# A change to a kernel

A Trainium2 kernel in raw Bass. Each change is traced through the code before it is run; then its result is given, and at the end why.

## The inputs

From the reference program:

~~~python
D_MODEL = 1024
BATCH = 1
SEQ = 512
DEPTH = 2
DEC_BATCH = 8
DEC_SEQ = 1
PAST_LEN = 2048
PAGE_SIZE = 128
N_META = 16
N_MIXERS = 2
N_ATTN_LAYERS = (DEPTH + 1) // 2
N_SSD_LAYERS = DEPTH // 2
N_HEADS = 16
HEAD_DIM = D_MODEL // N_HEADS
N_KV_HEADS = 4
N_IDX_HEADS = 8
IDX_DIM = 64
TOPK_MAX = 256
Q_BLOCK = 128
Q_DIM = N_HEADS * HEAD_DIM
KV_DIM = N_KV_HEADS * HEAD_DIM
QI_DIM = N_IDX_HEADS * IDX_DIM
ATTN_IN_DIM = Q_DIM + 2 * KV_DIM + QI_DIM + IDX_DIM + N_IDX_HEADS
D_INNER = 2 * D_MODEL
SSD_HEAD_DIM = 64
SSD_HEADS = D_INNER // SSD_HEAD_DIM
SSD_GROUPS = 4
HEADS_PER_GROUP = SSD_HEADS // SSD_GROUPS
D_STATE = 128
CONV_W = 4
CONV_DIM = D_INNER + 2 * SSD_GROUPS * D_STATE
SSD_IN_DIM = D_INNER + CONV_DIM + SSD_HEADS
CHUNK = 128
FFN_HIDDEN = 2816
EPS = 1e-6
kernel_name = 'dsa_ssd_macaron_meta_hybrid_step'
~~~

## The kernel

This version passes the check below. Parts that the changes do not touch are left out, as marked.

~~~python
from contextlib import ExitStack
import numpy as np
import concourse.bass as bass
from concourse import mybir
F32 = mybir.dt.float32
F32R = mybir.dt.float32r
BF16 = mybir.dt.bfloat16
I32 = mybir.dt.int32
U32 = mybir.dt.uint32
ALU = mybir.AluOpType
ACT = mybir.ActivationFunctionType
AX = mybir.AxisListType
ds = bass.ds
P = 128
D = 1024
DT = D // P
META, SEQ, S = 16, 512, 8
T = META + SEQ
N = T + S
H = N // 2
# ... lines 21 to 23 left out
NH, NKV, REP, HD = 16, 4, 4, 64
# ... lines 25 to 34 left out
DI = 2048
ZT, XT, BT, CT = 16, 16, 4, 4
CVT = XT + BT + CT
SH, SG = 32, 4
# ... lines 39 to 42 left out
BLK = 16
CREDIT = 2
NORM_AT = 6
SECTIONS = []
# ... lines 47 to 49 left out
    for g, kt in enumerate(GROUPS):
# ... lines 51 to 60 left out
BASE = {name: base for name, base, _ in SECTIONS}
COUNT = {name: count for name, _, count in SECTIONS}
# ... lines 63 to 67 left out
        self.eng, self.sem, self.n, self.at = eng, sem, 0, 0
    def link(self, ins):
        ins.then_inc(self.sem, 1)
        self.n += 1
        self.eng.wait_ge(self.sem, self.n + self.at)
# ... lines 73 to 79 left out
        self.at = i * per
# ... lines 81 to 84 left out
        self.at = 0
def build(nc, I, O, upto=99):
    ctx = ExitStack()
    def sb(name, shape, dt=F32, where=None):
        return (where or ctx).enter_context(nc.sbuf_tensor(name, shape, dt))
    def sem(name):
        return ctx.enter_context(nc.semaphore(name))
    acc = ctx.enter_context(nc.psum_tensor("acc", [P, 8, 512], F32))
    xT = sb("xT", [P, DT, N])
    raw = sb("raw", [P, 2, BLK * P])
    wh, wl = sb("wh", [P, 2, BLK * P], F32R), sb("wl", [P, 2, BLK * P], F32R)
    scr = sb("scr", [P, 4, N])
    silu_a, hid = scr[:, 0:2], scr[:, 2:4]
    sq, ssum, rstd = sb("sq", [P, N]), sb("ssum", [P, N]), sb("rstd", [P, N])
# ... lines 99 to 105 left out
    w_loaded = [sem("w_loaded0"), sem("w_loaded1")]
    wh_ready, wl_ready = sem("wh_ready"), sem("wl_ready")
    chunk_done = sem("chunk_done")
    epilogue_done = sem("epilogue_done")
# ... lines 110 to 112 left out
    ssum_ready, norm_sum_done, std_ready = sem("ssum_ready"), sem("norm_sum_done"), sem("std_ready")
    x_squared, sq_ready = sem("x_squared"), sem("sq_ready")
    xh_ready, xl_ready = sem("xh_ready"), sem("xl_ready")
    gate_in_ready, hid_ready = sem("gate_in_ready"), sem("hid_ready")
    dve_chain, pool_chain, act_chain = sem("dve_chain"), sem("pool_chain"), sem("act_chain")
    out_done = sem("out_done")
    ident, negm = sb("ident", [P, P]), sb("negm", [P, P])
# ... lines 120 to 137 left out
    xh, xl = sb("xh", [P, DT, N], F32R, x_ctx), sb("xl", [P, DT, N], F32R, x_ctx)
# ... lines 139 to 181 left out
    ssd_ctx = ExitStack()
    zT = sb("zT", [P, ZT, N], F32, ssd_ctx)
    xbc = sb("xbc", [P, CVT, N], F32, ssd_ctx)
    convw, convb = sb("convw", [P, CVT, 4], F32, ssd_ctx), sb("convb", [P, CVT], F32, ssd_ctx)
    window = sb("window", [P, CVT, S, 4], F32, ssd_ctx)
    tail = sb("tail", [P, CVT, 3], F32, ssd_ctx)
    featp = sb("featp", [P, 2, XT], F32, ssd_ctx)
    headp = sb("headp", [P, 2, SH], F32, ssd_ctx)
# ... lines 190 to 195 stand in the diff
    y_ctx.close()
    x_ctx.close()
    scan_ctx = ExitStack()
    hst = sb("hst", [P, SH, HD], F32, scan_ctx)
    xr, xd = sb("xr", [P, SH, HD], F32, scan_ctx), sb("xd", [P, SH, HD], F32, scan_ctx)
# ... lines 201 to 210 stand in the diff
    def halves(ap):
        return ap.rearrange("p (h n) -> p h n", h=2)
    def pair(slot, t=0, lo=0):
        return acc[:, slot * 4 + 2 * t:slot * 4 + 2 * t + 2, 0:(N - lo) // 2]
    def kept_from(section):
        return META if section in ("in30", "in31", "out30", "out31", "ssd_out") else 0
    def half_of(lo, h):
        return slice(lo + h * ((N - lo) // 2), lo + (h + 1) * ((N - lo) // 2))
    def chunks(eng, count, body, chain=None, per=0):
        if count // 2:
            with eng.Fori(0, count // 2) as i:
                if chain:
                    chain.loop(i, 2 * per)
                for u in range(2):
                    body(i * 2, u)
                if chain:
                    chain.end(count // 2)
        if count % 2:
            if chain:
                chain.loop(0, per)
            body(0, count - 1)
            if chain:
                chain.end(1)
    def sp_stream(sp, section, source, width, start=0, beside=None, between=None):
        base, count = BASE[section], COUNT[section]
        def load(i, u, wait=True):
            slot = (base + u) % 2
            if wait:
                sp.wait_ge(wl_ready, i + (base + u - 1))
            src = source[ds(i + (start + u), 1)].rearrange("a p c -> p (a c)")
            sp.dma_start(raw[:, slot, 0:width], src).then_inc(w_loaded[slot], 16)
        if base == 0:
            with sp.Fori(1, count // 2) as i:
                for u in range(2):
                    load(i * 2, u)
                beside(i - 1)
        elif beside:
            with sp.Fori(0, count // 2) as i:
                for u in range(2):
                    load(i * 2, u)
                beside(i)
        elif between:
            load(0, 0)
            load(0, 1)
            between()
            with sp.Fori(1, count // 2) as i:
                for u in range(2):
                    load(i * 2, u)
            if count % 2:
                load(0, count - 1)
        else:
            chunks(sp, count, load)
    def act_round(act, base, i, u):
        n, slot = base + u, (base + u) % 2
        act.wait_ge(chunk_done, i + (n + 1))
        act.wait_ge(w_loaded[slot], 8 * i + 16 * (n // 2 + 1))
        nc.scalar.activation(wh[:, slot], raw[:, slot], ACT.Copy).then_inc(wh_ready, 1)
# ... lines 268 to 274 left out
        base, gb = BASE[f"in{f}{g}"], GBASE[f, g]
# ... lines 276 to 289 left out
        base, count = BASE[section], COUNT[section]
# ... lines 291 to 298 left out
        base, count = BASE[section], COUNT[section]
# ... lines 300 to 307 left out
        n, slot = base + u, (base + u) % 2
# ... lines 309 to 319 left out
        base, gb = BASE[f"in{f}{g}"], GBASE[f, g]
# ... lines 321 to 341 left out
        base, count = BASE[section], COUNT[section]
# ... lines 343 to 351 left out
    def dve_residual(dve, section, scale, tiles=1, ahead=True):
        base, count = BASE[section], COUNT[section]
# ... lines 354 to 374 left out
    def dve_normed_out(dve, chain, section, dst, k, count, first=0, tiles=2):
        base = BASE[section] + first
# ... lines 377 to 403 left out
    def pool_sumsq(pool, chain, k, section, tiles=1):
# ... lines 405 to 416 left out
    def pool_rests(pool, base, count):
        pool.wait_ge(wl_ready, base)
        def body(i, u):
            n, slot = base + u, (base + u) % 2
            pool.wait_ge(wh_ready, i + (n + 1))
            nc.gpsimd.tensor_tensor(wl[:, slot], raw[:, slot], wh[:, slot].bitcast(F32),
                                    ALU.subtract).then_inc(wl_ready, 1)
        chunks(pool, count, body)
    def pool_ffn_in(pool, chain, f, g):
        base, gb, count = BASE[f"in{f}{g}"], GBASE[f, g], COUNT[f"in{f}{g}"]
# ... lines 427 to 436 left out
        first = [BASE["in00"], BASE["attn_in"], BASE["in10"], BASE["in20"], BASE["ssd_in"], BASE["in30"]][k]
# ... lines 438 to 441 left out
        slot, first = norm_slot(k)
# ... lines 443 to 453 left out
    def pe_pairs(pe, section, ready, first=0, count=None, tiles=2, norm=None):
        base = BASE[section] + first
        lo = META if section == "ssd_in" and first == 13 else kept_from(section)
        def body(i, u, norm=None):
            n, slot = base + u, (base + u) % 2
            pe.wait_ge(epilogue_done, i + (n + 1))
            pe.wait_ge(wl_ready, i + (n + 1))
            for kt in range(DT):
                if norm is not None and kt == (NORM_AT if norm else NORM_AT + 1):
                    pe_norm(pe, norm)
                ready(kt)
                for t in range(tiles):
                    c = (kt * 2 + t) * P
                    for w, x in ((wh, xh), (wh, xl), (wl, xh)):
                        for h in range(2):
                            mm = nc.tensor.matmul(acc[:, slot * 4 + 2 * t + h, 0:(N - lo) // 2], w[:, slot, c:c + P],
                                                  x[:, kt, half_of(lo, h)],
                                                  start=(kt == 0 and w is wh and x is xh),
                                                  stop=(kt == DT - 1 and w is wl))
            mm.then_inc(chunk_done, 1)
        count = COUNT[section] if count is None else count
        if norm is None:
            chunks(pe, count, body)
            return
        body(0, 0, norm)
        pe.wait_ge(std_ready, norm + 1)
        body(0, 1)
        with pe.Fori(1, count // 2) as i:
            for u in range(2):
                body(i * 2, u)
    def pe_singles(pe, section, kts, rh, rl, ready):
        base, lo = BASE[section], kept_from(section)
# ... lines 486 to 531 left out
    dve_side = sem("dve_side")
# ... lines 533 to 541 left out
    SKEYS = NPG + 1
# ... lines 543 to 588 left out
        for c, first, m in VBLOCKS:
# ... lines 590 to 596 left out
        mm = nc.tensor.matmul(acc[:, 7, 64:96], swap[:], hT[:, QI0:QI0 + QIT, T:N], start=True, stop=True)
# ... lines 598 to 607 left out
        mm = nc.tensor.matmul(acc[:, 7, 128:192], ones[0:S, :], wsel[:].rearrange("p s h -> p (s h)"), start=True, stop=True)
# ... lines 609 to 1239 left out
    conv_ready, conv_used = sem("conv_ready"), sem("conv_used")
    params_loaded, dt_turned, dt_ready = sem("params_loaded"), sem("dt_turned"), sem("dt_ready")
    dt_e, dt_x = sem("dt_e"), sem("dt_x")
    cum_done, cum_read, decay_ready = sem("cum_done"), sem("cum_read"), sem("decay_ready")
    xturned, xr_ready, xd_ready = sem("xturned"), sem("xr_ready"), sem("xd_ready")
    cb_done, cb_ready = sem("cb_done"), sem("cb_ready")
    ab_done, ec_ready, cs_ready = sem("ab_done"), sem("ec_ready"), sem("cs_ready")
    arg_ready, e_ready, m_ready = sem("arg_ready"), sem("e_ready"), sem("m_ready")
    y_done, st_done, y_read, h_ready = sem("y_done"), sem("st_done"), sem("y_read"), sem("h_ready")
# ... lines 1249 to 1254 stand in the diff
    yn_ready, yh_ready, yl_ready = sem("yn_ready"), sem("yh_ready"), sem("yl_ready")
    SSD_STORES = 3
    CONVS = 2 * 12
    BX, BC = XT, XT + BT
    scrf = scr[:].rearrange("p a n -> p (a n)")
# ... lines 1260 to 1267 stand in the diff
        k = NORM["ssd"]
        def params():
            sp.wait_ge(epilogue_done, BASE["ssd_in"] + CREDIT)
            for dst, name in ((convw, "conv_w"), (convb, "conv_b"), (window, "state_conv"), (featp, "feature_params")):
                sp.dma_start(dst[:].rearrange({2: "p a -> p a", 3: "p a b -> p (a b)", 4: "p a b c -> p (a b c)"}[len(dst.shape)]),
# ... lines 1273 to 1305 stand in the diff
        def normed(kt):
# ... lines 1307 to 1330 stand in the diff
                    h = 4 * b + i
                    mm = nc.tensor.matmul(acc[:, 6 + b % 2, i * m:(i + 1) * m], dA[0:m, c, h:h + 1].broadcast_to([m, P]),
# ... lines 1333 to 1337 left out
            def y(b):
# ... lines 1339 to 1344 left out
                for i in range(4):
                    h = 4 * b + i
                    rows = slice((h % 2) * HD, (h % 2) * HD + HD)
# ... lines 1348 to 1361 left out
            for b in range(9):
                if b < 8:
                    if b % 2 == 0:
                        if b >= 4:
                            pe.wait_ge(cb_ready, SG * c + b // 2 - 1)
                        cb(b // 2)
                    ab(b)
                if b >= 1:
                    y(b - 1)
                    if b % 2 == 0:
# ... lines 1372 to 1397 stand in the diff
                mm = nc.tensor.matmul(acc[:, (g % 2) * 2 + h, 0:(N - META) // 2], ones[:], ssum[:, half_of(META, h)],
                                      start=True, stop=True)
            mm.then_inc(gsum_done, 1)
        pe.wait_ge(gstd, SG)
        pe_singles(pe, "ssd_out", XT, lambda kt: yh[:, kt], lambda kt: yl[:, kt], lambda kt: pe.wait_ge(yl_ready, kt + 1))
    def act_ssd(act):
        base = BASE["ssd_in"]
        def conv_tail(i, u):
# ... lines 1406 to 1408 left out
            nc.scalar.copy(tail[:, tiles, :], stage[:, :, T:T + 3]).then_inc(tail_kept, 1)
        def conv_silu(i, u):
            for t in range(2):
                tile = ds(i * 2 + (2 * u + t), 1)
                nc.scalar.activation(xbc[:, tile, 0:T].rearrange("p a n -> p (a n)"), conv[:, t], ACT.Silu,
                                     bias=convb[:, tile]).then_inc(conv_used, 1)
        def conv_chunk(i, u, first=False):
# ... lines 1416 to 1430 stand in the diff
            for u in range(2):
                conv_chunk(i * 2, u)
# ... lines 1433 to 1451 stand in the diff
            nc.scalar.activation(decay[0:m], decay[0:m], ACT.Exp).then_inc(decay_ready, 1)
            for b in range(8):
# ... lines 1454 to 1457 left out
                src = acc[:, 6 + b % 2, 0:4 * m].rearrange("p (i l) -> p i l", i=4)
                if c:
# ... lines 1460 to 1467 stand in the diff
                act.wait_ge(gated, n + 1)
                if n >= 1:
                    act.wait_ge(gsum_step, n)
                nc.scalar.activation(sq[:, META:N], xbc[:, n, META:N], ACT.Square).then_inc(gsq, 1)
            act.wait_ge(gsum_done, g + 1)
            if g:
                act.wait_ge(yn_ready, GAIN * g)
            nc.scalar.activation(halves(rstd[:, META:N]), acc[:, (g % 2) * 2:(g % 2) * 2 + 2, 0:(N - META) // 2], ACT.Sqrt, bias=epsc[:, 0:1],
                                 scale=SG / DI).then_inc(gstd, 1)
            for t in range(GAIN):
# ... lines 1478 to 1485 stand in the diff
        base = BASE["ssd_in"]
        k = NORM["ssd"]
        dve.wait_ge(g_ready, GBASE[2, 1] + GROUPS[1] + CREDIT)
        nc.vector.memset(stage[:, :, 0:3], 0.0).then_inc(conv_ready, CREDIT)
        nc.vector.memset(credit[:, 3:4], 0.0).then_inc(conv_used, CREDIT)
        nc.vector.memset(credit[:, 2:3], 0.0).then_inc(tail_kept, 1)
        dve.wait_ge(conv_ready, 2)
        def conv_chunk(i, u, first=False):
            n, slot = base + u, (base + u) % 2
# ... lines 1495 to 1501 stand in the diff
            for t in range(2):
                nc.vector.tensor_tensor(halves(stage[:, t, 3:3 + N]), pair(slot, t), halves(rstd[:]), ALU.mult
                                        ).then_inc(epilogue_done if t else dve_side, 1)
            dve.wait_ge(epilogue_done, i + (n + 1 + CREDIT))
# ... lines 1506 to 1517 left out
        with dve.Fori(1, 6) as i:
            chain.loop(i, 12)
            chain.at = (i - 1) * 12
# ... lines 1521 to 1569 stand in the diff
                dve.wait_ge(xd_ready, c)
            nc.vector.tensor_copy(cum[0:m, 0], acc[0:m, 5, 0:SH]).then_inc(dve_side, 1)
            chain.link(nc.vector.tensor_copy(cum[:, 1], acc[:, 5, SH:2 * SH]))
            nc.vector.tensor_tensor(decay[0:m], cum[0:m, 1], cum[0:m, 0], ALU.subtract).then_inc(cum_read, 1)
            dve.wait_ge(xturned, c + 1)
            nc.vector.tensor_tensor(xr[0:m], acc[0:m, 0:4, :].rearrange("p b (h d) -> p (b h) d", d=HD),
                                    dtok[0:m, c].unsqueeze(2).broadcast_to([m, SH, HD]), ALU.mult).then_inc(xr_ready, 1)
# ... lines 1577 to 1579 left out
            def arg(b):
# ... lines 1581 to 1584 left out
                for i in range(4):
                    h = 4 * b + i
                    ins = nc.vector.tensor_scalar(Et[0:m, b % 2, i, 0:m], acc[0:m, 6 + b % 2, i * m:(i + 1) * m],
# ... lines 1588 to 1602 left out
            def outputs(g):
# ... lines 1604 to 1615 left out
                else:
# ... lines 1617 to 1619 left out
                    nc.vector.tensor_tensor(hg, hg, st, ALU.add).then_inc(h_ready, 1)
            for b in range(10):
# ... lines 1622 to 1624 left out
                    arg(b)
                if 1 <= b <= 8:
# ... lines 1627 to 1660 stand in the diff
                y = xbc[:, t, META:N]
                nc.vector.tensor_tensor(y, y, zT[:, t, META:N], ALU.mult).then_inc(gated, 1)
        gate(0)
        for g in range(SG):
# ... lines 1665 to 1667 left out
            chain.link(nc.vector.reciprocal(rstd[:, META:N], rstd[:, META:N]))
            for t in range(g * GAIN, (g + 1) * GAIN):
                y = xbc[:, t, META:N]
# ... lines 1671 to 1679 stand in the diff
            if c:
                pool.wait_ge(st_done, SG * c)
            nc.gpsimd.tensor_tensor(xd[0:m], xr[0:m], decay[0:m].unsqueeze(2).broadcast_to([m, SH, HD]), ALU.mult
                                    ).then_inc(xd_ready, 1)
            if c:
                for b in range(8):
                    pool.wait_ge(ec_ready, 8 * (c - 1) + b + 1)
# ... lines 1687 to 1699 stand in the diff
                pool.wait_ge(gsq, n + 1)
                if t == 0:
                    if g:
                        pool.wait_ge(gsum_done, g)
                    else:
                        pool.wait_ge(norm_sum_done, NORM["ssd"] + 1)
                    ins = nc.gpsimd.tensor_copy(ssum[:, META:N], sq[:, META:N])
# ... lines 1707 to 1712 left out
            for t in range(GAIN):
                n = g * GAIN + t
                pool.wait_ge(yh_ready, n + 1)
                nc.gpsimd.tensor_tensor(yl[:, n, META:N], xbc[:, n, META:N], yh[:, n, META:N].bitcast(F32), ALU.subtract
                                        ).then_inc(yl_ready, 1)
    tail_kept = sem("tail_kept")
# ... lines 1719 to 1725 stand in the diff
    def last(f):
# ... lines 1727 to 1815 left out
        chain = Chain(dve, dve_chain)
# ... lines 1817 to 1849 left out
        chain = Chain(pool, pool_chain)
# ... lines 1851 to 1905 left out
    rest = heads[:, D:]
    cols = np.concatenate([q, rest, np.zeros((D, 18 * P - D - rest.shape[1]), np.float32)], axis=1)
# ... lines 1908 to 1924 left out
    z, xbc, dt = w[:, :DI], w[:, DI:DI + CVT * P], w[:, DI + CVT * P:]
# ... lines 1926 to 1945 left out
    hp = r["hT"].reshape(P, SH, HD).transpose(1, 2, 0).reshape(1, 1, SH, HD, P)
    hs = r["hs"].transpose(0, 2, 1, 3).reshape(1, S, SH, HD, P)
# ... lines 1948 to 1957 left out
    ins = {k[3:]: nc.dram_tensor(k, v.shape, mybir.dt.from_np(v.dtype), kind="ExternalInput").ap() for k, v in arrays.items()}
# ... lines 1959 to 1962 left out
~~~

## The check

Each version is built for the chip and then run in the instruction-level simulator with its race detector on. The run must end, and the outputs must be finite and agree with the reference within bounds. A version can fail by a data race, a semaphore race, a deadlock, NaN or inf, wrong values, a read of memory that it has not written, or a refusal by the build. The simulator fills memory that was never written with NaN and refuses most reads of bytes that still belong to an earlier tile.

## Change 1, to the kernel above

~~~diff
--- before.py
+++ after.py
@@ -190,6 +190,7 @@
     dtok, dA = sb("dtok", [P, 5, SH], F32, ssd_ctx), sb("dA", [P, 5, SH], F32, ssd_ctx)
     decay, cum = sb("decay", [P, SH], F32, ssd_ctx), sb("cum", [P, 2, SH], F32, ssd_ctx)
     cdecay = sb("cdecay", [P, SH], F32, ssd_ctx)
+    dt_zero, headT = sb("dt_zero", [P, 5 * SH], F32, ssd_ctx), sb("headT", [SH, 2], F32, ssd_ctx)
     ssd_ctx.close()
     y_ctx = ExitStack()
     yl = sb("yl", [P, XT, N], F32R, y_ctx)
@@ -201,10 +202,6 @@
     Et = sb("Et", [P, 2, 4, P], F32, scan_ctx)
     Ct = sb("Ct", [P, 2, 4, P], F32, scan_ctx)
     scan_ctx.close()
-    step_ctx = ExitStack()
-    hs = sb("hs", [P, 2, XT, P], F32, step_ctx)
-    hp = sb("hp", [P, 2, XT, P], F32, step_ctx)
-    step_ctx.close()
     yh_ctx = ExitStack()
     yh = sb("yh", [P, XT, N], F32R, yh_ctx)
     yh_ctx.close()
@@ -1249,6 +1246,9 @@
     ssd_out_done, sx_done, sx_ready = sem("ssd_out_done"), sem("sx_done"), sem("sx_ready")
     hs_loaded = [sem("hs_loaded0"), sem("hs_loaded1")]
     bc_done, bx_ready, hs_decayed, hs_ready = sem("bc_done"), sem("bx_ready"), sem("hs_decayed"), sem("hs_ready")
+    sd_x, sd_e = sem("sd_x"), sem("sd_e")
+    x_away, x_back = sem("x_away"), sem("x_back")
+    gz_done, gz_read = sem("gz_done"), sem("gz_read")
     hc_ready = sem("hc_ready")
     hs_stored = [sem("hs_stored0"), sem("hs_stored1")]
     gated, gsq, gsum_ready, gsum_done, gstd = sem("gated"), sem("gsq"), sem("gsum_ready"), sem("gsum_done"), sem("gstd")
@@ -1260,8 +1260,11 @@
     half_scr = scrf.rearrange("p (u n) -> p u n", u=2)
     stage, conv = half_scr[:, :, 0:3 + N], half_scr[:, :, 3 + N:3 + N + T]
     Btok, CBm = scrf[:, 0:512], scrf[:, 512:768].rearrange("p (a l) -> p a l", a=2)
-    dtx, dax = (scrf[:, 768 + 128 * a:896 + 128 * a].rearrange("p (t s) -> p t s", s=S) for a in range(2))
-    ysam = scrf[:, 1024:1152].rearrange("p (t s) -> p t s", s=S)
+    dtx, dax, ysam = (ssum[:, 128 * a:128 * (a + 1)].rearrange("p (t s) -> p t s", s=S) for a in range(3))
+    hs = xT[:].rearrange("p t n -> p (t n)")[:, 0:2 * XT * P].rearrange("p (u t n) -> p u t n", u=2, t=XT)
+    x_kept = O["yT"].rearrange("(t p) n -> p t n", p=P)
+    hp = scrf[:, 0:XT * P].rearrange("p (u t n) -> p u t n", u=2, t=XT // 2)
+    sdt = cum[0:SH].rearrange("p a h -> p (a h)")
     SCHUNKS = [(c, min(P, T - c * P)) for c in range(5)]
     GAIN, GEXP = XT // SG, SH // SG
     def sp_ssd(sp):
@@ -1273,33 +1276,54 @@
                              I[name]).then_inc(params_loaded, 16)
             sp.dma_start(headp[:].rearrange("p a b -> p (a b)"), I["head_params"].partition_broadcast(P).rearrange(
                 "p a b -> p (a b)")).then_inc(params_loaded, 16)
-        sp_stream(sp, "ssd_in", I["w_ssd_in"], BLK * P, between=params)
-        base = BASE["ssd_out"]
-        for u in range(2):
-            sp.wait_ge(wl_ready, base + u - 1)
-            sp.dma_start(raw[:, (base + u) % 2], I["w_ssd_out"][u]).then_inc(w_loaded[(base + u) % 2], 16)
-        sp.wait_ge(conv_used, CREDIT + CONVS + 1)
-        sp.dma_start(O["conv_prompt"], tail[:].rearrange("p a b -> p (a b)")).then_inc(ssd_out_done, 16)
-        sp.dma_start(O["conv_sample"], window[:].rearrange("p a b c -> p (a b c)")).then_inc(ssd_out_done, 16)
+            for a in range(2):
+                sp.dma_start(headT[:, a:a + 1], I["head_params"].rearrange("o (a h) -> a h o", a=2)[a]).then_inc(params_loaded, 16)
+        def weights(n):
+            at, source = BASE["ssd_in"] + n, I["w_ssd_in"][n] if n < 21 else I["w_ssd_out"][n - 21]
+            sp.wait_ge(wl_ready, at - 1)
+            sp.dma_start(raw[:, at % 2], source).then_inc(w_loaded[at % 2], 16)
+        def load_state(s):
+            if s >= 2:
+                sp.wait_ge(hc_ready, 2 * (s - 1))
+                sp.wait_ge(hs_stored[s % 2], 16 * (s // 2))
+            sp.dma_start(hs[:, s % 2], I["state_ssm"][s]).then_inc(hs_loaded[s % 2], 16)
+        weights(0)
+        weights(1)
+        params()
+        sp.dma_start(x_kept, xT[:]).then_inc(x_away, 16)
+        with sp.Fori(1, 6) as i:
+            for u in range(2):
+                at = BASE["ssd_in"] + u
+                sp.wait_ge(wl_ready, i * 2 + (at - 1))
+                sp.dma_start(raw[:, at % 2], I["w_ssd_in"][ds(i * 2 + u, 1)].rearrange("a p c -> p (a c)")
+                             ).then_inc(w_loaded[at % 2], 16)
+        weights(12)
+        sp.wait_ge(x_away, 16)
+        sp.wait_ge(norm_sum_done, k + 1)
+        sp.wait_ge(xl_ready, DT * (k + 1))
+        load_state(0)
+        load_state(1)
+        for b in range(12):
+            if b < 10:
+                weights(13 + b)
+            if 2 <= b - 3 < S:
+                load_state(b - 3)
+            if 0 <= b - 4 < S:
+                store_state(sp, b - 4)
+            if b == 4:
+                sp.wait_ge(conv_used, CREDIT + CONVS + 1)
+                sp.dma_start(O["conv_prompt"], tail[:].rearrange("p a b -> p (a b)")).then_inc(ssd_out_done, 16)
+                sp.dma_start(O["conv_sample"], window[:].rearrange("p a b c -> p (a b c)")).then_inc(ssd_out_done, 16)
+        for e in range(2):
+            sp.wait_ge(hs_stored[e], 16 * S // 2)
+        sp.wait_ge(hc_ready, 2 * S)
+        sp.dma_start(xT[:], x_kept).then_inc(x_back, 16)
         sp.wait_ge(h_ready, SG * 5)
         sp.dma_start(O["hT"], hst[:].rearrange("p h d -> p (h d)")).then_inc(ssd_out_done, 16)
-        sp.wait_ge(y_read, SG * 5)
-        sp.wait_ge(ssd_out_done, 48)
-        for s in range(S):
-            if s >= 2:
-                sp.wait_ge(hc_ready, s - 1)
-                sp.wait_ge(hs_stored[s % 2], 16 * (s // 2))
-            sp.dma_start(hs[:, s % 2], I["state_ssm"][s]).then_inc(hs_loaded[s % 2], 16)
-            if s >= 1:
-                store_state(sp, s - 1)
-        store_state(sp, S - 1)
-        for e in range(2):
-            sp.wait_ge(hs_stored[e], 16 * S // 2)
-        for u in range(2, COUNT["ssd_out"]):
-            sp.wait_ge(wl_ready, base + u - 1)
-            sp.dma_start(raw[:, (base + u) % 2], I["w_ssd_out"][u]).then_inc(w_loaded[(base + u) % 2], 16)
+        for n in range(23, 21 + COUNT["ssd_out"]):
+            weights(n)
     def store_state(sp, s):
-        sp.wait_ge(hs_ready, s + 1)
+        sp.wait_ge(hs_ready, 2 * (s + 1))
         sp.dma_start(O["hs"][s], hs[:, s % 2]).then_inc(hs_stored[s % 2], 16)
     def pe_ssd(pe):
         k = NORM["ssd"]
@@ -1307,24 +1331,75 @@
             pe.wait_ge(xl_ready, DT * k + kt + 1)
         pe_pairs(pe, "ssd_in", normed, 0, 12, norm=k)
         pe_pairs(pe, "ssd_in", normed, 12, 1, 1)
-        pe_pairs(pe, "ssd_in", normed, 13, 8)
+        def gate_tile(b, t):
+            n = BASE["ssd_in"] + 13 + b
+            slot = n % 2
+            if t == 0:
+                pe.wait_ge(wl_ready, n + 1)
+                pe.wait_ge(gz_read, b) if b else pe.wait_ge(epilogue_done, n - 1 + CREDIT)
+            elif b:
+                pe.wait_ge(epilogue_done, n + CREDIT)
+            for kt in range(DT):
+                c = (kt * 2 + t) * P
+                for w, x in ((wh, xh), (wh, xl), (wl, xh)):
+                    for h in range(2):
+                        mm = nc.tensor.matmul(acc[:, 2 * t + h, 0:(N - META) // 2], w[:, slot, c:c + P],
+                                              x[:, kt, half_of(META, h)], start=(kt == 0 and w is wh and x is xh),
+                                              stop=(kt == DT - 1 and w is wl))
+            mm.then_inc(chunk_done if t else gz_done, 1)
+        def turn_dt():
+            pe.wait_ge(epilogue_done, BASE["ssd_in"] + 13 + CREDIT)
+            for c, m in SCHUNKS:
+                m = m + S if c == 4 else m
+                mm = nc.tensor.transpose(acc[0:m, 5, c * SH:(c + 1) * SH], sq[0:SH, c * P:c * P + m], ident[0:SH, 0:SH])
+            mm.then_inc(dt_turned, 1)
+        def spread_dt():
+            pe.wait_ge(sx_ready, 1)
+            for h in range(SH):
+                rows = slice((h % 2) * HD, (h % 2) * HD + HD)
+                mm = nc.tensor.matmul(acc[rows, 4, h // 2 * 2 * S:(h // 2 + 1) * 2 * S], ident[0:SH, h:h + 1].broadcast_to([SH, HD]),
+                                      sdt[:, 0:2 * S], start=True, stop=True)
+            mm.then_inc(sx_done, 1)
+        def spread_bc(s):
+            if s == 0:
+                pe.wait_ge(conv_used, CREDIT + CONVS + 1)
+            if s == 1:
+                pe.wait_ge(sx_ready, 2)
+                pe.wait_ge(dt_x, 1)
+            if s >= 2:
+                pe.wait_ge(hc_ready, 2 * (s - 1))
+            for a, first in enumerate((BX, BC)):
+                for g in range(SG):
+                    mm = nc.tensor.matmul(acc[:, 6 - 2 * (s % 2) + a, g * P:(g + 1) * P],
+                                          xbc[:, first + g, T + s:T + s + 1].broadcast_to([P, P]), ident[:],
+                                          start=True, stop=True)
+            mm.then_inc(bc_done, 1)
+        for b in range(8):
+            gate_tile(b, 0)
+            if b == 0:
+                turn_dt()
+            gate_tile(b, 1)
+            if b == 0:
+                spread_dt()
+            spread_bc(b)
+        pe.wait_ge(dt_ready, 1)
+        pe.wait_ge(gz_read, 8)
         pe.wait_ge(epilogue_done, BASE["ssd_out"] + CREDIT)
         for c, m in SCHUNKS:
-            m = m + S if c == 4 else m
-            mm = nc.tensor.transpose(acc[0:m, 7, c * SH:(c + 1) * SH], sq[0:SH, c * P:c * P + m], ident[0:SH, 0:SH])
-        mm.then_inc(dt_turned, 1)
-        pe.wait_ge(dt_ready, 1)
-        pe.wait_ge(conv_used, CREDIT + CONVS + 1)
-        for c, m in SCHUNKS:
             cols = slice(c * P, c * P + m)
+            def turn_x(first, last):
+                for t in range(first, last):
+                    mm = nc.tensor.transpose(acc[0:m, t // 4, (t % 4) * P:(t % 4 + 1) * P], xbc[:, t, cols], ident[:])
+                return mm
             if c:
                 pe.wait_ge(y_read, SG * c)
                 pe.wait_ge(h_ready, SG * c)
+            else:
+                turn_x(0, XT)
+                pe.wait_ge(hc_ready, 2 * S)
             nc.tensor.matmul(acc[0:m, 5, 0:SH], upto1[0:m, 0:m], dA[0:m, c, :], start=True, stop=True)
             nc.tensor.matmul(acc[:, 5, SH:2 * SH], ones[0:m, :], dA[0:m, c, :], start=True, stop=True).then_inc(cum_done, 1)
-            for t in range(XT + BT):
-                mm = nc.tensor.transpose(acc[0:m, t // 4, (t % 4) * P:(t % 4 + 1) * P], xbc[:, t, cols], ident[:])
-            mm.then_inc(xturned, 1)
+            turn_x(0 if c else XT, XT + BT).then_inc(xturned, 1)
             def ab(b):
                 pe.wait_ge(arg_ready, 8 * c + b - 1) if 8 * c + b >= 2 else None
                 for i in range(4):
@@ -1372,26 +1447,8 @@
                         state(b // 2 - 1)
         pe.wait_ge(y_read, SG * 5)
         pe.wait_ge(h_ready, SG * 5)
-        pe.wait_ge(sx_ready, 1)
-        for h in range(SH):
-            rows = slice((h % 2) * HD, (h % 2) * HD + HD)
-            for a, src in enumerate((dtok[0:24, 4, h:h + 1], decay[0:24, h:h + 1])):
-                mm = nc.tensor.matmul(acc[rows, a, h // 2 * S:(h // 2 + 1) * S], src.broadcast_to([24, HD]),
-                                      ident[0:24, 16:24], start=True, stop=True)
-        mm.then_inc(sx_done, 1)
-        for s in range(S):
-            if s >= 2:
-                pe.wait_ge(hc_ready, s - 1)
-            for a, first in enumerate((BX, BC)):
-                for g in range(SG):
-                    mm = nc.tensor.matmul(acc[:, 2 + 2 * a + s % 2, g * P:(g + 1) * P],
-                                          xbc[:, first + g, T + s:T + s + 1].broadcast_to([P, P]), ident[:],
-                                          start=True, stop=True)
-            mm.then_inc(bc_done, 1)
         for g in range(SG):
             pe.wait_ge(gsum_ready, g + 1)
-            if g == 0:
-                pe.wait_ge(hc_ready, S)
             if g >= 2:
                 pe.wait_ge(gstd, g - 1)
             for h in range(2):
@@ -1416,15 +1473,19 @@
             act_round(act, base + 1, i, u)
             if first:
                 act_std(act, NORM["ssd"])
-                act.wait_ge(params_loaded, 16 * 5)
+                act.wait_ge(params_loaded, 16 * 7)
             else:
                 conv_tail(i, u - 1)
                 conv_silu(i, u - 1)
-        def gate_chunk(i, u):
-            act_round(act, base + 14, i, u)
-            act.wait_ge(epilogue_done, i + (base + 13 + u + 1 + CREDIT))
-            z = zT[:, ds(i * 2 + 2 * u, 2), META:N]
+        def gate_silu(b):
+            act.wait_ge(epilogue_done, base + 13 + b + 1 + CREDIT)
+            z = zT[:, 2 * b:2 * b + 2, META:N]
             nc.scalar.activation(z, z, ACT.Silu).then_inc(act_chain, 1)
+        def decayed_state(s):
+            act.wait_ge(hs_loaded[s % 2], 16 * (s // 2 + 1))
+            for t in range(XT):
+                ins = nc.scalar.activation(hs[:, s % 2, t], hs[:, s % 2, t], ACT.Copy, scale=dax[:, t, s:s + 1])
+                ins.then_inc(hs_decayed if t % 8 == 7 else act_chain, 1)
         conv_chunk(0, 0, True)
         conv_chunk(0, 1)
         with act.Fori(1, 6) as i:
@@ -1433,19 +1494,30 @@
         act_round(act, base + 13, 0, 0)
         conv_tail(0, 11)
         conv_silu(0, 11)
-        gate_chunk(0, 0)
+        act_round(act, base + 14, 0, 0)
+        act.wait_ge(sd_x, 1)
+        nc.scalar.activation(sdt[:, 24:32], sdt[:, 16:24], ACT.Exp, scale=-1.0).then_inc(sd_e, 1)
+        nc.scalar.activation(headT[:, 1:2], headT[:, 1:2], ACT.Exp).then_inc(sd_e, 1)
         act.wait_ge(conv_ready, CREDIT + CONVS + 1)
         nc.scalar.activation(xbc[:, :, T:N], sconv, ACT.Silu).then_inc(conv_used, 1)
-        gate_chunk(0, 1)
-        with act.Fori(1, 4) as i:
-            for u in range(2):
-                gate_chunk(i * 2, u)
-        e, u1 = dtmp[:, 1], dtmp[:, 2]
-        act.wait_ge(dt_x, 1)
-        nc.scalar.activation(e, dtmp[:, 0], ACT.Exp, scale=-1.0).then_inc(dt_e, 1)
-        act.wait_ge(dt_x, 2)
-        nc.scalar.activation(dtmp[:, 3], u1, ACT.Ln).then_inc(dt_e, 1)
-        nc.scalar.activation(headp[:, 1], headp[:, 1], ACT.Exp).then_inc(dt_e, 1)
+        act.wait_ge(sd_x, 2)
+        nc.scalar.activation(sdt[:, 40:48], sdt[:, 32:40], ACT.Ln).then_inc(sd_e, 1)
+        act.wait_ge(sd_x, 3)
+        nc.scalar.activation(sdt[:, 8:16], sdt[:, 8:16], ACT.Exp).then_inc(sx_ready, 1)
+        gate_silu(0)
+        for b in range(1, 8):
+            act_round(act, base + 14 + b, 0, 0)
+            if b == 1:
+                act.wait_ge(dt_x, 1)
+                nc.scalar.activation(dt_exp, dt_d, ACT.Exp, scale=-1.0).then_inc(dt_e, 1)
+                nc.scalar.activation(headp[:, 1], headp[:, 1], ACT.Exp).then_inc(dt_e, 1)
+                act.wait_ge(sx_ready, 2)
+            if b == 2:
+                act.wait_ge(dt_x, 2)
+                nc.scalar.activation(dt_ln, dt_1e, ACT.Ln).then_inc(dt_e, 1)
+            decayed_state(b - 1)
+            gate_silu(b)
+        decayed_state(S - 1)
         for c, m in SCHUNKS:
             act.wait_ge(cum_read, c + 1)
             nc.scalar.activation(cdecay[:], cum[:, 1], ACT.Exp).then_inc(decay_ready, 1)
@@ -1460,8 +1532,6 @@
                     nc.scalar.activation(Ct[:, b % 2, :, 0:m], src, ACT.Exp).then_inc(ec_ready, 1)
                 act.wait_ge(arg_ready, k + 1)
                 nc.scalar.activation(Et[0:m, b % 2, :, 0:m], Et[0:m, b % 2, :, 0:m], ACT.Exp).then_inc(e_ready, 1)
-        act.wait_ge(h_ready, SG * 5)
-        nc.scalar.activation(decay[0:24], dA[0:24, 4], ACT.Exp).then_inc(sx_ready, 1)
         for g in range(SG):
             for t in range(GAIN):
                 n = g * GAIN + t
@@ -1478,8 +1548,7 @@
                 n = g * GAIN + t
                 act.wait_ge(yn_ready, n + 1)
                 if n == 0:
-                    for e in range(2):
-                        act.wait_ge(hs_stored[e], 16 * S // 2)
+                    act.wait_ge(ssd_out_done, 48)
                 nc.scalar.activation(yh[:, n, META:N], xbc[:, n, META:N], ACT.Copy).then_inc(yh_ready, 1)
         act_rounds(act, "ssd_out")
     def dve_ssd(dve, chain):
@@ -1495,7 +1564,7 @@
             dve_rest(dve, base + 1, i, u)
             if first:
                 dve_rstd(dve, chain, k)
-                dve.wait_ge(params_loaded, 16 * 5)
+                dve.wait_ge(params_loaded, 16 * 7)
             dve.wait_ge(conv_ready, i * 2 + (2 * u + 2))
             dve.wait_ge(chunk_done, i + (n + 1 + CREDIT))
             dve.wait_ge(tail_kept, i + (u + 1))
@@ -1521,49 +1590,105 @@
             for u in range(2):
                 conv_chunk(i * 2, u)
             chain.end(5)
+        n = base + 12
+        dve.wait_ge(chunk_done, n + 1 + CREDIT)
+        nc.vector.tensor_tensor(halves(sq[0:SH]), acc[0:SH, (n % 2) * 4:(n % 2) * 4 + 2, 0:H], halves(rstd[0:SH]), ALU.mult
+                                ).then_inc(epilogue_done, 1)
+        s8 = [sdt[:, 8 * a:8 * (a + 1)] for a in range(8)]
+        s_dt, s_dA, s_abs, s_exp, s_1e, s_ln, s_x, s_zero = s8
+        dve.wait_ge(epilogue_done, n + 1 + CREDIT)
+        chain.link(nc.vector.tensor_scalar(s_x, sq[0:SH, T:N], headT[:, 0:1], None, ALU.add))
+        nc.vector.scalar_tensor_tensor(s_abs, s_x, -1.0, s_x, ALU.mult, ALU.max).then_inc(sd_x, 1)
         dve.wait_ge(conv_used, CREDIT + CONVS)
         dve.wait_ge(tail_kept, 13)
         dve.wait_ge(conv_ready, CREDIT + CONVS)
         chain.link(nc.vector.tensor_tensor(swork, window[:], convw[:].unsqueeze(2).broadcast_to([P, CVT, S, 4]), ALU.mult))
         chain.link(nc.vector.tensor_reduce(sconv, swork, AX.X, ALU.add))
         nc.vector.tensor_tensor(sconv, sconv, convb[:].unsqueeze(2).broadcast_to([P, CVT, S]), ALU.add).then_inc(conv_ready, 1)
-        n = base + 12
-        dve.wait_ge(chunk_done, n + 1 + CREDIT)
-        nc.vector.tensor_tensor(halves(sq[0:SH]), acc[0:SH, (n % 2) * 4:(n % 2) * 4 + 2, 0:H], halves(rstd[0:SH]), ALU.mult
-                                ).then_inc(epilogue_done, 1)
-        def gate_chunk(i, u):
-            n, slot = base + 13 + u, (base + 13 + u) % 2
-            dve.wait_ge(chunk_done, i + (n + 1 + CREDIT))
-            for t in range(2):
-                z = halves(zT[:, ds(i * 2 + (2 * u + t), 1), META:N].rearrange("p a n -> p (a n)"))
-                nc.vector.tensor_tensor(z, pair(slot, t, META), halves(rstd[:, META:N]), ALU.mult
-                                        ).then_inc(epilogue_done if t else dve_side, 1)
-        chunks(dve, 8, gate_chunk)
-        x, e, u1, ln = dtmp[:, 4], dtmp[:, 1], dtmp[:, 2], dtmp[:, 3]
+        dve.wait_ge(sd_e, 1)
+        nc.vector.tensor_scalar(s_1e, s_exp, 1.0, None, ALU.add).then_inc(sd_x, 1)
+        dve.wait_ge(sd_x, 2)
+        chain.link(nc.vector.tensor_scalar(s_abs, s_1e, 1.0, None, ALU.subtract))
+        chain.link(nc.vector.tensor_scalar(s_zero, s_abs, 0.0, None, ALU.is_equal))
+        chain.link(nc.vector.tensor_tensor(s_abs, s_abs, s_zero, ALU.add))
+        chain.link(nc.vector.reciprocal(s_abs, s_abs))
+        dve.wait_ge(sd_e, 3)
+        chain.link(nc.vector.tensor_tensor(s_ln, s_ln, s_abs, ALU.mult))
+        chain.link(nc.vector.tensor_tensor(s_ln, s_ln, s_zero, ALU.add))
+        chain.link(nc.vector.tensor_tensor(s_ln, s_ln, s_exp, ALU.mult))
+        chain.link(nc.vector.scalar_tensor_tensor(s_dt, s_x, 0.0, s_ln, ALU.max, ALU.add))
+        chain.link(nc.vector.tensor_scalar(s_x, s_dt, -1.0, None, ALU.mult))
+        nc.vector.tensor_scalar(s_dA, s_x, headT[:, 1:2], None, ALU.mult).then_inc(sd_x, 1)
+        def gate_out(b, t):
+            n = base + 13 + b
+            dve.wait_ge(chunk_done, n + 1 + CREDIT) if t else dve.wait_ge(gz_done, b + 1)
+            z = halves(zT[:, 2 * b + t, META:N])
+            nc.vector.tensor_tensor(z, acc[:, 2 * t:2 * t + 2, 0:(N - META) // 2], halves(rstd[:, META:N]), ALU.mult
+                                    ).then_inc(epilogue_done if t else gz_read, 1)
+        def over_state(s, hf, a, src, ready):
+            for g in (2 * hf, 2 * hf + 1):
+                h4 = hp[:, hf, g % 2 * GAIN:(g % 2 + 1) * GAIN]
+                ins = nc.vector.tensor_tensor(h4, acc[:, 6 - 2 * (s % 2) + a, g * P:(g + 1) * P].unsqueeze(1).broadcast_to([P, GAIN, P]),
+                                              src[:, g * GAIN:(g + 1) * GAIN], ALU.mult)
+                ins.then_inc(ready if g % 2 else dve_side, 1)
+        def outer(s):
+            dve.wait_ge(bc_done, s + 1)
+            if s:
+                dve.wait_ge(hs_reduced, 2 * s)
+            for hf in range(2):
+                over_state(s, hf, 0, dtx[:, :, s:s + 1].broadcast_to([P, XT, P]), bx_ready)
+        def read_out(s):
+            for hf in range(2):
+                j = 2 * s + hf
+                dve.wait_ge(hs_ready, j + 1)
+                over_state(s, hf, 1, hs[:, s % 2], hc_ready)
+                dve.wait_ge(hc_ready, j + 1)
+                nc.vector.tensor_reduce(ysam[:, hf * 8:hf * 8 + 8, s], hp[:, hf], AX.X, ALU.add).then_inc(hs_reduced, 1)
+        gate_out(0, 0)
+        dve.wait_ge(dt_turned, 1)
+        dve.wait_ge(sd_x, 3)
+        chain.link(nc.vector.memset(dt_x0, 0.0))
+        nc.vector.tensor_copy(dt_x0[:, 0:4 * SH], acc[:, 5, 0:4 * SH]).then_inc(dve_side, 1)
+        chain.link(nc.vector.tensor_copy(dt_x0[0:24, 4 * SH:5 * SH], acc[0:24, 5, 4 * SH:5 * SH]))
+        x3 = dt_x0.rearrange("p (c h) -> p c h", h=SH)
+        chain.link(nc.vector.tensor_tensor(x3, x3, headp[:, 0].unsqueeze(1).broadcast_to([P, 5, SH]), ALU.add))
+        nc.vector.scalar_tensor_tensor(dt_d, dt_x0, -1.0, dt_x0, ALU.mult, ALU.max).then_inc(dt_x, 1)
+        gate_out(0, 1)
+        dve.wait_ge(sx_done, 1)
         dve.wait_ge(conv_used, CREDIT + CONVS + 1)
-        chain.link(nc.vector.memset(x, 0.0))
-        dve.wait_ge(dt_turned, 1)
-        nc.vector.tensor_copy(x[:, 0:4 * SH], acc[:, 7, 0:4 * SH]).then_inc(dve_side, 1)
-        chain.link(nc.vector.tensor_copy(x[0:24, 4 * SH:5 * SH], acc[0:24, 7, 4 * SH:5 * SH]))
-        x3 = x.rearrange("p (c h) -> p c h", h=SH)
-        chain.link(nc.vector.tensor_tensor(x3, x3, headp[:, 0].unsqueeze(1).broadcast_to([P, 5, SH]), ALU.add))
-        nc.vector.scalar_tensor_tensor(dtmp[:, 0], x, -1.0, x, ALU.mult, ALU.max).then_inc(dt_x, 1)
-        dve.wait_ge(dt_e, 1)
-        nc.vector.tensor_scalar(u1, e, 1.0, None, ALU.add).then_inc(dt_x, 1)
-        dve.wait_ge(dt_x, 2)
-        d, zero = dtmp[:, 0], dtmp[:, 5]
-        chain.link(nc.vector.tensor_scalar(d, u1, 1.0, None, ALU.subtract))
-        chain.link(nc.vector.tensor_scalar(zero, d, 0.0, None, ALU.is_equal))
-        chain.link(nc.vector.tensor_tensor(d, d, zero, ALU.add))
-        chain.link(nc.vector.reciprocal(d, d))
-        dve.wait_ge(dt_e, 3)
-        chain.link(nc.vector.tensor_tensor(ln, ln, d, ALU.mult))
-        chain.link(nc.vector.tensor_tensor(ln, ln, zero, ALU.add))
-        chain.link(nc.vector.tensor_tensor(ln, ln, e, ALU.mult))
-        dtf = dtok[:].rearrange("p c h -> p (c h)")
-        chain.link(nc.vector.scalar_tensor_tensor(dtf, x, 0.0, ln, ALU.max, ALU.add))
-        nc.vector.scalar_tensor_tensor(dA[:], dtok[:], -1.0, headp[:, 1].unsqueeze(1).broadcast_to([P, 5, SH]),
-                                       ALU.mult, ALU.mult).then_inc(dt_ready, 1)
+        both = acc[:, 4, 0:XT * 2 * S].rearrange("p (t s) -> p t s", s=2 * S)
+        chain.link(nc.vector.tensor_copy(dax, both[:, :, S:2 * S]))
+        nc.vector.tensor_tensor(dtx, both[:, :, 0:S], xbc[:, 0:XT, T:N], ALU.mult).then_inc(sx_ready, 1)
+        dve.wait_ge(sx_ready, 2)
+        for b in range(1, 8):
+            outer(b - 1)
+            if b == 1:
+                dve.wait_ge(dt_e, 1)
+                nc.vector.tensor_scalar(dt_1e, dt_exp, 1.0, None, ALU.add).then_inc(dt_x, 1)
+            if b == 2:
+                dve.wait_ge(dt_x, 2)
+                chain.link(nc.vector.tensor_scalar(dt_d, dt_1e, 1.0, None, ALU.subtract))
+                chain.link(nc.vector.tensor_scalar(dt_zero[:], dt_d, 0.0, None, ALU.is_equal))
+                chain.link(nc.vector.tensor_tensor(dt_d, dt_d, dt_zero[:], ALU.add))
+                chain.link(nc.vector.reciprocal(dt_d, dt_d))
+            if b == 3:
+                dve.wait_ge(dt_e, 3)
+                chain.link(nc.vector.tensor_tensor(dt_ln, dt_ln, dt_d, ALU.mult))
+                chain.link(nc.vector.tensor_tensor(dt_ln, dt_ln, dt_zero[:], ALU.add))
+                chain.link(nc.vector.tensor_tensor(dt_ln, dt_ln, dt_exp, ALU.mult))
+                chain.link(nc.vector.scalar_tensor_tensor(dt_ln, dt_x0, 0.0, dt_ln, ALU.max, ALU.add))
+                nc.vector.scalar_tensor_tensor(dA[:], dtok[:], -1.0, headp[:, 1].unsqueeze(1).broadcast_to([P, 5, SH]),
+                                               ALU.mult, ALU.mult).then_inc(dt_ready, 1)
+            gate_out(b, 0)
+            read_out(b - 1)
+            gate_out(b, 1)
+        outer(S - 1)
+        read_out(S - 1)
+        xs = xbc[:, 0:XT, T:N]
+        dve.wait_ge(hs_reduced, 2 * S)
+        chain.link(nc.vector.tensor_tensor(xs, xs, featp[:, 0].unsqueeze(2).broadcast_to([P, XT, S]), ALU.mult))
+        chain.link(nc.vector.tensor_tensor(xs, xs, ysam, ALU.add))
+        dve.wait_ge(dt_ready, 1)
         for c, m in SCHUNKS:
             dve.wait_ge(cum_done, c + 1)
             if c:
@@ -1627,34 +1752,6 @@
                     times_cb(b - 1)
                 if b >= 3 and b % 2 == 1:
                     outputs((b - 3) // 2)
-        dve.wait_ge(sx_done, 1)
-        chain.link(nc.vector.tensor_copy(dax, acc[:, 1, 0:XT * S].rearrange("p (t s) -> p t s", s=S)))
-        nc.vector.tensor_tensor(dtx, acc[:, 0, 0:XT * S].rearrange("p (t s) -> p t s", s=S), xbc[:, 0:XT, T:N], ALU.mult
-                                ).then_inc(sx_ready, 1)
-        dve.wait_ge(sx_ready, 2)
-        for s in range(S):
-            e = s % 2
-            dve.wait_ge(bc_done, s + 1)
-            if s == 0:
-                dve.wait_ge(ssd_out_done, 48)
-            if s >= 2:
-                dve.wait_ge(hs_reduced, s - 1)
-            hp4 = hp[:, e].rearrange("p (g t) n -> p g t n", g=SG)
-            for g in range(SG):
-                ins = nc.vector.tensor_tensor(hp4[:, g], acc[:, 2 + e, g * P:(g + 1) * P].unsqueeze(1).broadcast_to([P, GAIN, P]),
-                                              dtx[:, g * GAIN:(g + 1) * GAIN, s].unsqueeze(2).broadcast_to([P, GAIN, P]), ALU.mult)
-                ins.then_inc(bx_ready if g == SG - 1 else dve_side, 1)
-            dve.wait_ge(hs_ready, s + 1)
-            for g in range(SG):
-                ins = nc.vector.tensor_tensor(hp4[:, g], acc[:, 4 + e, g * P:(g + 1) * P].unsqueeze(1).broadcast_to([P, GAIN, P]),
-                                              hs[:, e, g * GAIN:(g + 1) * GAIN, :], ALU.mult)
-                ins.then_inc(hc_ready if g == SG - 1 else dve_side, 1)
-            dve.wait_ge(hc_ready, s + 1)
-            nc.vector.tensor_reduce(ysam[:, :, s], hp[:, e], AX.X, ALU.add).then_inc(hs_reduced, 1)
-        xs = xbc[:, 0:XT, T:N]
-        dve.wait_ge(hs_reduced, S)
-        chain.link(nc.vector.tensor_tensor(xs, xs, featp[:, 0].unsqueeze(2).broadcast_to([P, XT, S]), ALU.mult))
-        chain.link(nc.vector.tensor_tensor(xs, xs, ysam, ALU.add))
         dve.wait_ge(y_read, SG * 5)
         def gate(g):
             for t in range(g * GAIN, (g + 1) * GAIN):
@@ -1671,9 +1768,28 @@
                 nc.vector.scalar_tensor_tensor(y, y, featp[:, 1, t:t + 1], rstd[:, META:N], ALU.mult, ALU.mult
                                                ).then_inc(yn_ready, 1)
         dve.wait_ge(wl_ready, BASE["ssd_out"] + 1)
+        dve.wait_ge(x_back, 16)
         dve_residual(dve, "ssd_out", 1.0)
     def pool_ssd(pool, chain):
-        pool_rests(pool, BASE["ssd_in"] + 13, COUNT["ssd_in"] - 12)
+        def rest(n):
+            slot = n % 2
+            pool.wait_ge(wh_ready, n + 1)
+            nc.gpsimd.tensor_tensor(wl[:, slot], raw[:, slot], wh[:, slot].bitcast(F32), ALU.subtract).then_inc(wl_ready, 1)
+        def stepped_state(s):
+            for hf in range(2):
+                j = 2 * s + hf
+                pool.wait_ge(hs_decayed, j + 1)
+                pool.wait_ge(bx_ready, j + 1)
+                h8 = hs[:, s % 2, 8 * hf:8 * hf + 8]
+                nc.gpsimd.tensor_tensor(h8, h8, hp[:, hf], ALU.add).then_inc(hs_ready, 1)
+        base = BASE["ssd_in"]
+        pool.wait_ge(wl_ready, base + 13)
+        rest(base + 13)
+        rest(base + 14)
+        for b in range(1, 8):
+            rest(base + 14 + b)
+            stepped_state(b - 1)
+        stepped_state(S - 1)
         for c, m in SCHUNKS:
             pool.wait_ge(decay_ready, 2 * c + 2)
             pool.wait_ge(xr_ready, 2 * c + 1)
@@ -1687,13 +1803,6 @@
                     c4 = Ct[:, b % 2, :, 0:m]
                     nc.gpsimd.tensor_tensor(c4, c4, xbc[:, BC + b // 2, c * P:c * P + m].unsqueeze(1).broadcast_to([P, 4, m]),
                                             ALU.mult).then_inc(cs_ready, 1)
-        pool.wait_ge(sx_ready, 2)
-        for s in range(S):
-            e = s % 2
-            pool.wait_ge(hs_loaded[e], 16 * (s // 2 + 1))
-            chain.link(nc.gpsimd.tensor_tensor(hs[:, e], hs[:, e], dax[:, :, s].unsqueeze(2).broadcast_to([P, XT, P]), ALU.mult))
-            pool.wait_ge(bx_ready, s + 1)
-            nc.gpsimd.tensor_tensor(hs[:, e], hs[:, e], hp[:, e], ALU.add).then_inc(hs_ready, 1)
         for g in range(SG):
             for t in range(GAIN):
                 n = g * GAIN + t
@@ -1719,7 +1828,9 @@
     gsum_step, hs_reduced = sem("gsum_step"), sem("hs_reduced")
     swork = scrf[:, 0:CVT * S * 4].rearrange("p (t s j) -> p t s j", t=CVT, s=S)
     sconv = scrf[:, CVT * S * 4:CVT * S * 5].rearrange("p (t s) -> p t s", t=CVT)
-    dtmp = scrf[:, 1152:1152 + 6 * 5 * SH].rearrange("p (a n) -> p a n", a=6)
+    sq3 = sq[:, 0:3 * 5 * SH].rearrange("p (a n) -> p a n", a=3)
+    dt_x0, dt_exp, dt_1e = sq3[:, 0], sq3[:, 1], sq3[:, 2]
+    dt_ln, dt_d = dtok[:].rearrange("p c h -> p (c h)"), dA[:].rearrange("p c h -> p (c h)")
     AFTER = {0: NORM["attn"], 1: NORM["ffn2"], 2: NORM["ssd"]}
     ffns = ["ffn0", "attn", "ffn1", "ffn2", "ssd", "ffn3"]
     order = ffns[:upto]
~~~

### Trace

1. The hunks, in order.
 - SBUF: `dt_zero` and `headT` join `ssd_ctx`; `step_ctx` goes. `hs` becomes a view of `xT`, `hp` of `scr`, `dtx/dax/ysam` of `ssum`, `sdt` of `cum`. `dt_x0/dt_exp/dt_1e` lie in `sq`, `dt_ln` in `dtok`, `dt_d` in `dA`.
 - Six semaphores are added.
 - SP: explicit weight stream, `xT` parked in `O["yT"]`, state loads and stores among the weights, restore on `x_back`.
 - PE: gate tiles in banks 0-3, `turn_dt` bank 5, `spread_dt` bank 4, `spread_bc` banks 6,7 or 4,5; x transposes for c=0 moved earlier.
 - ACT: sample softplus, state decay, split rounds. DVE: the same chains interleaved with gates. Pool: rests interleaved with state adds.

2. View sizes. N=536. `hs` needs 2*16*128=4096 of `xT`'s 4288. `hp` needs 2048 of `scr`'s 2144. `ssum` holds 384 of 536. `sq3` holds 480. `sdt` has 64 columns, exactly eight groups of 8. `Et/Ct/hst/xr/xd` total 32768 B, under the 34304 B of `xh`+`xl` whose place they take. The growth is 648 B a partition; the full total cannot be formed.

3. Is `xT` safe to overwrite? The copy out follows `params()`, which waits `epilogue_done >= BASE+CREDIT`, so earlier residuals are in. `load_state(0)` follows `x_away` 16, `norm_sum_done` k+1 and `xl_ready` DT*(k+1). These cover the copy, the squares and the splits. The restore waits both `hs_stored` at 64 (four stores each) and `hc_ready` 16; DVE waits `x_back` 16 before the residual. The declared shape of `O["yT"]` is left out, as is that of `head_params`, which must be [1,64] for `"o (a h) -> a h o"`; the old `partition_broadcast` use is consistent with that.

4. Does the first gate tile overwrite chunk 12's PSUM? It writes banks 0,1 after `epilogue_done >= n-1+CREDIT`, which is chunk 11 finished, not chunk 12. Chunk 12 sits at `(n % 2) * 4`, so the parity of `BASE["ssd_in"]` decides. Each ffn gives 22 in-chunks over its groups, and two out sections of 8 if each output tile takes one chunk: even. `attn_in` has 18 tiles, so 9 chunks; `attn_out` is 4 or 8 chunks. The base then comes out odd (three ffns + 9 + an even count), and chunk 12 is in slot 1, banks 4,5. The section table itself is omitted, but the change's choice of bank 5 for `turn_dt` only after `BASE+13+CREDIT` agrees. Chunk 11 held banks 0-3 and is done.

5. Later banks. `gate_tile(b,0)` waits `gz_read` b, `gate_tile(b,1)` waits chunk n-1's epilogue. `spread_dt` uses bank 4 after chunk 12 was read. `spread_bc(0)` uses banks 6,7, last held by chunk 10. `spread_bc(1)` uses 4,5 after `sx_ready` 2 (bank 4 read) and `dt_x` 1 (bank 5 read). For s>=2 `hc_ready 2*(s-1)` means state s-2 has read both banks: s=2 needs 2, s=7 needs 12. The Trainium skill's PSUM page forbids two engines in one bank and quadrant at once; DVE on 6,7 while PE writes 4,5 is disjoint. For c=0, `turn_x(0,XT)` takes banks 0-3 after `gz_read` 8 and the last epilogue, and banks 4,5 after `hc_ready` 16.

6. Sample softplus. `s_x` reads `sq` after `epilogue_done` and `headT` after `params_loaded` 112 = 7*16 (4+1+2 DMAs). `sd_x` goes 1, 2, 3; `sd_e` 1 exp, 2 head exp, 3 Ln. Overwriting `s_abs` comes after `sd_e` 1. Exp on 8:16 follows `sd_x` 3 and gives `sx_ready` 1. `spread_dt` then has dt in columns 0:8 and decay in 8:16 per pair of heads, and DVE splits `S:2*S` to `dax` and `0:S` to `dtx`. With u-1=0, the sequence gives 1*e, correct.

7. Prompt softplus. The memset of `dt_x0` waits `dt_turned`, so PE has read `sq[0:SH]`, and `s_x` read it earlier on DVE with a wait. `dt_d` is written, ACT reads it (`dt_e` 1), DVE overwrites it at b=2 after `dt_e` 1. `dt_ln` is read after `dt_e` 3. `dA` is final at `dt_ready`; PE waits for that. The full last chunk (24 rows) is copied at 24 rows.

8. `hp` over `scr`: the first `outer(0)` follows `conv_used` CREDIT+CONVS+1, so `sconv` was read; `tail_kept` 13 closes `stage`. `outer(s)` waits `hs_reduced` 2s. `read_out` writes `hp[:,hf]` after `hs_ready` j+1, when Pool has read it. The reduce waits `hc_ready` j+1. `Btok/CBm` come after `cum_read`, later than the reductions on DVE.

9. State slots: load s=2 waits `hc_ready` 2 and `hs_stored[0]` 16; s=7 waits 12 and 48. Decay waits 16*(s//2+1), Pool waits `hs_decayed` and `bx_ready` j+1. Counts per state are two for `hs_decayed`, `bx_ready`, `hs_ready`, `hc_ready` and `hs_reduced`, ending at 16. Pointer `dax[:, t, s:s+1]` is a legal [P,1] scale.

10. Deadlock? b=0: ACT rounds 13 and 14 need chunks 11 and 12 only. `sd_x` 1 comes from DVE after chunk 12, and DVE's `conv_used` wait is met by ACT's `conv_silu(0,11)` before. PE `spread_dt` waits ACT, whose exps do not wait on PE. Middle trip, ACT b=5: round 19 is loaded by SP b=6; `decayed_state(4)` needs SP b=7, where `weights(20)` waits rest 18, done at Pool b=4, and `hc_ready` 6 from state 2. SP b=6's `store_state(2)` needs ACT b=3. Last: `weights(22)` waits rest 20 (ACT b=6); `load_state(7)` at b=10 needs `hc_ready` 12. Pool puts `rest` before the state add, so PE's b+1 weights do not wait on it. No cycle appears.

11. Weight counts: 0,1, the loop 2..11, 12, then 13..22, then 23..28, total 29=21+8. Pool rests 13..21 equal the old nine.

12. Removed waits: `yh` overlays `hst`; ACT now waits `ssd_out_done` 48, all three stores. `ssum` is overwritten by Pool after `gsq`, which follows `gated`, after `ysam` was read. Moved `xs` touches T:N only; the c=4 transposes read columns 512:528, below T. `act_chain` takes more increments; no printed wait uses it.

13. The riskiest access is `hs` over `xT`, closed by `x_away`, `norm_sum_done`, `xl_ready` and `x_back`; next is gate tile 0 in banks 0,1, closed by the odd base. The remaining doubt is in unseen DRAM shapes and the SBUF total. The forecast is that it will pass.

Verdict before the run: it passes the check (chance of passing: 77 in 100).

### Result

The version passed the check. It also gave the right result on a Trainium2 chip.

## Why change 1 passed

A near version failed with a data race:

~~~text
RaceCondition: Single-core race (core 0)
WRITE(xT) without proper synchronization with prior op READ(xT) which is DVE instruction #1368, but this WRITE is only synchronized with DVE instructions through #1367. The current op is SDMA packets on HWDGE queue of SP (qSPDynamicHW) engines 0,1,2,3,4,5,6,7,8,9,10,11,12,13,14,15 (#384 on engine 0).
Prior Instruction I-6259 : DVE TensorTensor wait:S[hs_ready]>=15 out=[dt.float32@scr_set:[[2144, 128], [1, 512]]] in=[dt.float32@acc_set+2560:[[4096, 128], [0, 4], [1, 128]], dt.float32@xT_set+2048:[[4288, 128], [1, 512]]] op=AluOpType.mult  update:S[dve_side]++1
[cut]
~~~

From that version to this one:

~~~diff
--- before.py
+++ after.py
@@ -1317,4 +1317,5 @@
         for e in range(2):
             sp.wait_ge(hs_stored[e], 16 * S // 2)
+        sp.wait_ge(hc_ready, 2 * S)
         sp.dma_start(xT[:], x_kept).then_inc(x_back, 16)
         sp.wait_ge(h_ready, SG * 5)
~~~

The tightest spot is the restore `sp.dma_start(xT[:], x_kept)`, because `hs` now lives inside `xT` and three engines touch it. The `hs_stored` waits (16 * 8 // 2 = 64 each) imply the last store, hence `hs_ready` 16 from Pool, hence `bx_ready` 16 from `outer(7)`. They say nothing of DVE's later `read_out(7)`, which also reads `hs`. `sp.wait_ge(hc_ready, 2 * S)` covers it: `hc_ready` reaches 16 with the last multiply of `read_out(7)`, and DVE's queue is strict FIFO by the Trainium skill's PSUM page.

The near version lacks only that line. Its message shows instruction I-6259 waiting on `hs_ready` >= 15, which is j = 14, state 7, half 0. It reads `xT_set+2048`, slot 1 of `hs`, and `acc_set+2560`, bank 5 = 6 - 2 + 1. It is DVE #1368; the restore was ordered only through #1367, which is likely the last multiply of `outer(7)`, the one that raises `bx_ready`.

The deciding rule comes from the code and the message: a DMA write over `hs` needs a wait on each engine's last read. Slot reloads have `hc_ready` at 2*(s-1); the first load has `x_away`, `norm_sum_done` and `xl_ready`. This version was run on a chip with the right result; the near version on a chip: not run.

The trace in hindsight. Step 3 decided it: it paired the restore with `hs_stored` at 64 and `hc_ready` 16, the latter being exactly the line the near version lacks. The closing step, naming what protects `hs` over `xT`, lists four waits and omits that one.

Step 4 inferred the odd base from left-out section counts, step 2 could not form the SBUF total, step 3 left two DRAM shapes open, and step 8's `Btok/CBm` writer is not printed. The pass settles that the build accepts the space and shapes and that no bank conflict was found at gate tile 0; it does not print the base itself.

To carry over. When a buffer becomes a view of a tensor that a DMA later restores, list every engine that reads the view and check that the restore waits on each one's last read; a completed store says nothing of a read that comes after what the store waited for.
